# A change to a kernel

A Trainium2 kernel in Tile for eight cores. Each change is traced through the code before it is run; then its result is given, and at the end why.

## The inputs

From the reference program:

~~~python
D_MODEL = 2048
BATCH = 1
SEQ = 256
DEPTH = 2
CHUNK = 64
D_MIX = D_MODEL
SSD_HEAD_DIM = 64
SSD_INNER = D_MIX // 2
SSD_HEADS = SSD_INNER // SSD_HEAD_DIM
SSD_GROUPS = 2
SSD_STATE = 128
SSD_CONV = 4
ATT_HEAD_DIM = 64
ATT_HEADS = (D_MIX // 4) // ATT_HEAD_DIM
ATT_KV_HEADS = 2
WINDOW = 128
WIN_CHUNKS = WINDOW // CHUNK
POOL_DIM = D_MIX // 4
POOL_WINDOWS = (2, 4, 8, 16)
POOL_GROUPS = len(POOL_WINDOWS)
POOL_GROUP_DIM = POOL_DIM // POOL_GROUPS
D_FF = 5632
FFN_CONV = 3
EPS = 1e-6
Z_COLS = SSD_INNER
XBC_COLS = SSD_INNER + 2 * SSD_GROUPS * SSD_STATE
DT_COLS = SSD_HEADS
Q_COLS = ATT_HEADS * ATT_HEAD_DIM
KV_COLS = ATT_KV_HEADS * ATT_HEAD_DIM
IN_COLS = Z_COLS + XBC_COLS + DT_COLS + Q_COLS + 2 * KV_COLS + POOL_DIM
MIX_OUT = SSD_INNER + Q_COLS + POOL_DIM
kernel_name = "hybrid_ssd_swa_pool_sandwich"
_drawn_inputs = setup_float32
def setup_float32(seed: int = 0) -> dict:
    key = jax.random.key(0)
    ks = jax.random.split(key, 24)
    f32 = jnp.float32
    nrm = lambda k, shape, sc: jax.random.normal(k, shape, f32) * sc
    dt0 = jnp.exp(jax.random.uniform(ks[5], (DEPTH, SSD_HEADS), f32, np.log(1e-3), np.log(1e-1)))
    return {
        "x": jax.random.normal(ks[0], (BATCH, SEQ, D_MODEL), f32),
        "norm_mix_pre": 1.0 + nrm(ks[1], (DEPTH, D_MODEL), 0.05),
        "w_in": nrm(ks[2], (DEPTH, D_MODEL, IN_COLS), D_MODEL ** -0.5),
        "conv_w": nrm(ks[3], (DEPTH, SSD_CONV, XBC_COLS), SSD_CONV ** -0.5),
        "conv_b": nrm(ks[4], (DEPTH, XBC_COLS), 0.01),
        "dt_bias": dt0 + jnp.log(-jnp.expm1(-dt0)),
        "a_log": jnp.log(jax.random.uniform(ks[6], (DEPTH, SSD_HEADS), f32, 1.0, 16.0)),
        "d_skip": 1.0 + nrm(ks[7], (DEPTH, SSD_HEADS), 0.1),
        "ssd_norm": 1.0 + nrm(ks[8], (DEPTH, SSD_INNER), 0.05),
        "attn_sinks": nrm(ks[9], (DEPTH, ATT_HEADS), 1.0),
        "pool_w": nrm(ks[10], (DEPTH, POOL_GROUPS, POOL_GROUP_DIM, POOL_GROUP_DIM), POOL_GROUP_DIM ** -0.5),
        "pool_scale": 1.0 + nrm(ks[11], (DEPTH, POOL_DIM), 0.1),
        "w_out": nrm(ks[12], (DEPTH, MIX_OUT, D_MODEL), MIX_OUT ** -0.5),
        "norm_mix_post": 1.0 + nrm(ks[13], (DEPTH, D_MODEL), 0.05),
        "norm_ffn_pre": 1.0 + nrm(ks[14], (DEPTH, D_MODEL), 0.05),
        "ffn_up": nrm(ks[15], (DEPTH, D_MODEL, 2 * D_FF), D_MODEL ** -0.5),
        "ffn_conv_w": nrm(ks[16], (DEPTH, FFN_CONV, 2 * D_FF), FFN_CONV ** -0.5),
        "ffn_conv_b": nrm(ks[17], (DEPTH, 2 * D_FF), 0.01),
        "ffn_down": nrm(ks[18], (DEPTH, D_FF, D_MODEL), D_FF ** -0.5),
        "norm_ffn_post": 1.0 + nrm(ks[19], (DEPTH, D_MODEL), 0.05),
    }
def setup_float32(seed=0):
    import zlib
    import numpy as np
    out = dict(_drawn_inputs(seed))
    spreads = {}
    factors = {'conv_b': 4.257, 'attn_sinks': 4.812, 'ffn_conv_b': 4.865}
    for name, (base, spread) in spreads.items():
        noise = np.random.default_rng([zlib.crc32(name.encode()), seed]).standard_normal(out[name].shape)
        drawn = base * np.exp(spread * noise) if base else spread * noise
        out[name] = __import__('jax').numpy.asarray(drawn.astype(out[name].dtype))
    for name, factor in factors.items():
        out[name] = (out[name] * factor).astype(out[name].dtype)
    return out
def setup_inputs():
    return {k: jnp.asarray(v).astype(jnp.bfloat16) for k, v in setup_float32(0).items()}
~~~

## The kernel

This version passes the check below. Parts that the changes do not touch are left out, as marked.

~~~python
import numpy as np
import ml_dtypes
import concourse.bass as bass
from concourse import mybir
BF = mybir.dt.bfloat16
F32 = mybir.dt.float32
I32 = mybir.dt.int32
ALU = mybir.AluOpType
ACTF = mybir.ActivationFunctionType
AX = mybir.AxisListType
NC8 = 8
KT = 16
HT = 128
OT = 16
NEG = -1.0e30
EPS = 1e-6
ALL8 = ("core_a", "core_b", "hbm")
def input_shard_spec():
    return {
        "ffn_down": (None, ALL8, None),
# ... lines 21 to 28 left out
def _tables():
# ... lines 30 to 32 left out
    negm = np.where(p[:, None] <= p[None, :], 0.0, NEG).astype(np.float32)
    cf = np.concatenate([ident, tri, np.ones((128, 128), np.float32), negm], axis=1)
    cb = np.concatenate([ident, np.ones((128, 128), np.float32)], axis=1).astype(ml_dtypes.bfloat16)
    pf = np.zeros((8, 128, 384 + 128), np.float32)
    pb = np.zeros((8, 128, 384), np.float32)
    for c in range(8):
        slope = 2.0 ** (-8.0 * (c + 1) / 8.0)
        for T in range(2):
# ... lines 41 to 46 left out
            if T == 0:
                pf[c, :, 0:128] = b
            else:
                pf[c, :, 128:384] = b
        r = np.arange(8)
        pf[c, 0:8, 384:512] = (r // 4 == c // 4)[:, None].astype(np.float32)
# ... lines 53 to 56 left out
        P = np.where((s <= t) & (s > t - win), 1.0 / cnt, 0.0) - (s == t)
        pb[c, :, 0:128] = P[0:128, 0:128]
        pb[c, :, 128:256] = P[0:128, 128:256]
        pb[c, :, 256:384] = P[128:256, 128:256]
    return cf, cb, pf, pb.astype(ml_dtypes.bfloat16)
def kernel(tc, ins, outs):
# ... lines 63 to 71 left out
    ga = nc.s_assert_within(pida >> 2, 0, 1, skip_runtime_bounds_check_because="partition_id is below 8")
    gg = nc.s_assert_within(pidg >> 2, 0, 1, skip_runtime_bounds_check_because="partition_id is below 8")
    gs = nc.s_assert_within(pid >> 2, 0, 1, skip_runtime_bounds_check_because="partition_id is below 8")
    gh = nc.s_assert_within(pid >> 1, 0, 3, skip_runtime_bounds_check_because="partition_id is below 8")
    V, S, T_, G = nc.vector, nc.scalar, nc.tensor, nc.gpsimd
    from contextlib import ExitStack
    es = ExitStack()
    with es:
        cpool = es.enter_context(tc.sbuf_pool(name="const", bufs=1))
        wpool = es.enter_context(tc.sbuf_pool(name="wts", bufs=1))
        xp = es.enter_context(tc.sbuf_pool(name="xchg", bufs=1))
        sp = es.enter_context(tc.sbuf_pool(name="work", bufs=2))
        st = es.enter_context(tc.sbuf_pool(name="stat", bufs=2))
        pmm = es.enter_context(tc.psum_pool(name="pmm", bufs=4))
        psm = es.enter_context(tc.psum_pool(name="psm", bufs=4))
        def mm_tile(dt=F32, shape=(128, 512)):
# ... lines 88 to 93 stand in the diff
        cf = cpool.tile([128, 512], F32, name="cf")
        pf = cpool.tile([128, 512], F32, name="pf")
        pb = cpool.tile([128, 384], BF, name="pb")
        rN = cpool.tile([128, 128], BF, name="rN")
        r2 = cpool.tile([64, 128], BF, name="r2")
        rF = sp.tile([8, 1408], BF, name="rF", tag="so")
        srow = cpool.tile([1, 16], BF, name="srow")
# ... lines 101 to 108 stand in the diff
        norms = ("norm_mix_pre", "norm_mix_post", "norm_ffn_pre", "norm_ffn_post")
        cw = ins["conv_w"].rearrange("l t c -> (l t) c")
        offs_a = (pida * 128, ga * 128 + 1024, ga * 128 + 1280)
        offs_g = (pidg * 128, gg * 128 + 1024, gg * 128 + 1280)
        def nrow(D, i):
            D(rN[32 * i:32 * i + 32, :], ins[norms[i]].rearrange("l (k p) -> (l k) p", p=128))
        nrow(DA, 0)
        for j in range(3):
            DA(r2[8 * j:8 * j + 8, :], cw[:, bass.ds(offs_a[j], 128)])
        DA(cf[:], cf_d[:])
        for j in range(3):
            DG(r2[24 + 2 * j:26 + 2 * j, :], ins["conv_b"][:, bass.ds(offs_g[j], 128)])
        for i in range(1, 4):
            nrow(DG, i)
        DG(r2[30:32, :], ins["ssd_norm"][:, :])
        DG(r2[32:34, 64:128], ins["pool_scale"][:, :])
        for i, (nm, n) in enumerate((("dt_bias", 4), ("a_log", 4), ("d_skip", 4), ("attn_sinks", 2))):
            DG(srow[0:1, 4 * i:4 * i + n], ins[nm].rearrange("l h -> (l h)").unsqueeze(0))
        DG(pf[:], pf_d[bass.ds(pidg, 1), :, :].rearrange("o p f -> (o p) f"))
        DG(pb[:], pb_d[bass.ds(pidg, 1), :, :].rearrange("o p f -> (o p) f"))
        for h in range(2):
            DG(xo[OT * h:OT * h + OT, :], ins["x"][0, bass.ds(pidg * OT + h * HT, OT), :])
        FFC = ((0, 0, 704), (704, 5632 + 640, 64), (768, 5632, 640))
        fw = ins["ffn_conv_w"].rearrange("l t c -> (l t) c")
        for d0, s0, n in FFC:
            DG(rF[0:6, d0:d0 + n], fw[:, bass.ds(pidg * 704 + s0, n)])
            DG(rF[6:8, d0:d0 + n], ins["ffn_conv_b"][:, bass.ds(pidg * 704 + s0, n)])
        Wl = []
        bulk = []
        def wdma(dst, src, depth):
            i = nc.sync.dma_start(dst, src)
            if depth and len(bulk) >= depth:
# ... lines 141 to 148 stand in the diff
                t = dst if dst is not None else wpool.tile([128, KT, n], BF, name=f"w_{name}", tag=f"w_{name}")
                st_ = KT // parts
                for i in range(parts):
                    wdma(t[:, i * st_:(i + 1) * st_, c0:c0 + n], win[:, i * st_:(i + 1) * st_, bass.ds(off, n)], dep)
                return t
            g = gs
            W["x"] = col("x", pid * 128 + 1024, 128)
            if l == 0:
                nc.sync.dma_start(xt[1][:], ins["x"][0, HT:2 * HT, :])
            vud = wpool.tile([128, KT, 194], BF, name="w_vud", tag="w_vud")
            W["B"] = col("B", g * 128 + 2048, 128)
            col("dt", pid * 2 + 2560, 2, dst=vud, c0=192, parts=1)
            W["C"] = col("C", g * 128 + 2304, 128)
            col("v", g * 64 + 3216, 64, dst=vud, c0=0, parts=2)
            col("u", gh * 128 + 3344, 128, dst=vud, c0=64)
            W["vud"] = vud
            qk = wpool.tile([128, KT, 128], BF, name="w_qk", tag="w_qk")
            col("q", pid * 64 + 2576, 64, dst=qk, c0=0, parts=2)
            col("k", g * 64 + 3088, 64, dst=qk, c0=64, parts=2)
            W["qk"] = qk
            W["z"] = col("z", pid * 128, 128)
# ... lines 170 to 177 stand in the diff
                wdma(wo[1][64:128, c], ins["w_out"][l, bass.ds(pid * 64 + 1536, 64), c], dep)
            for i in range(2):
# ... lines 180 to 185 stand in the diff
                t = wpool.tile([128, 2, 1408], BF, name=f"w_up{k}", tag=f"w_up{k}")
                for d0, s0, n in FFC:
# ... lines 188 to 193 stand in the diff
                t = wpool.tile([128, 2048], BF, name=f"w_dn{k}", tag=f"w_dn{k}")
                for i in range(2):
                    c = slice(1024 * i, 1024 * i + 1024)
# ... lines 197 to 205 stand in the diff
        scf = cpool.tile([128, 16], F32, name="scf")
        nega = cpool.tile([128, 4], F32, name="nega")
        dg = [cpool.tile([128, 12, 128], BF, name=f"diag{l}") for l in range(2)]
        def gcol(nm, l):
            return pcN[:, nm * 32 + l * 16:nm * 32 + l * 16 + 16]
        def make_diag(l):
            for j in range(3):
                for t in range(4):
                    c = 8 * j + 4 * l + t
                    V.tensor_scalar(dg[l][:, 4 * j + t, :], identb, pc2[:, c:c + 1], None, op0=ALU.mult)
        ps = sm_tile(BF, (128, 32))
        T_.transpose(ps[:], rN[0:32, :], identb[0:32, 0:32])
        V.tensor_copy(pcN[:, 0:32], ps[:])
        def params_mix():
            ps = sm_tile(BF, (128, 34))
            T_.transpose(ps[:], r2[0:34, :], identb[0:34, 0:34])
            V.tensor_copy(pc2[:], ps[:])
            make_diag(0)
            ps = sm_tile(F32, (128, 16))
            T_.matmul(ps[:, 0:14], onesb[0:1, :], srow[0:1, 0:14], start=True, stop=True)
            for hd in range(2):
                T_.matmul(ps[64 * hd:64 * hd + 64, 14:16], onesb[0:1, 0:64],
                          srow[0:1, 8 + hd:12:2], start=True, stop=True)
            V.tensor_copy(scf[:], ps[:])
            S.activation(nega[:], scf[:, 4:8], ACTF.Exp)
        def params_rest():
            ps = sm_tile(BF, (128, 128))
            T_.transpose(ps[:], rN[:], identb)
            V.tensor_copy(pcN[:, 32:128], ps[:, 32:128])
            ps = sm_tile(BF, (128, 11, 8))
            for j in range(11):
                T_.transpose(ps[:, j, :], rF[:, 128 * j:128 * j + 128], identb[0:8, 0:8])
            V.tensor_copy(pcF[:], ps[:])
            make_diag(1)
            ps = sm_tile(BF, (128, KT, 2 * OT))
            for k in range(KT):
# ... lines 242 to 250 stand in the diff
            V.memset(raw[j][:, 0:3], 0.0)
        xbc = [cpool.tile([128, 3, HT], BF, name=f"xbc{h}") for h in range(2)]
        kT = cpool.tile([64, 256], BF, name="kT")
        vu = [cpool.tile([128, 192], BF, name=f"vu{h}") for h in range(2)]
        xdt = [cpool.tile([128, 2, 64], BF, name=f"xdt{h}") for h in range(2)]
        la = [cpool.tile([128, 2], F32, name=f"la{h}") for h in range(2)]
# ... lines 257 to 292 stand in the diff
                for i in range(4):
                    k = 4 * k4 + i
                    T_.transpose(ps[:, i * 128:(i + 1) * 128], xt[h][:, k * 128:(k + 1) * 128], identb)
                for i in range(4):
                    k = 4 * k4 + i
                    o = hC[h][:, k, :]
                    i_ = ps[:, i * 128:(i + 1) * 128]
                    if i % 2:
                        V.tensor_scalar(o, i_, pcN[:, k:k + 1], None, op0=ALU.mult)
# ... lines 302 to 310 stand in the diff
            nsem[0] += 1
            return s
        def a2a(h, src):
            s = next_sem()
            inc = cc.remote_dma_broadcast_einops(rA[h][:], src[:], remote_sem=s, rearrange="R p S f -> S p R f")
            cc.wait_inc(s, inc, acquire=[rA[h][:]])
        def ag(h, src):
            s = next_sem()
            inc = cc.remote_dma_broadcast_einops(rG[h][:], src[:], remote_sem=s, repeat="R p k t -> S p R k t")
            cc.wait_inc(s, inc, acquire=[rG[h][:]])
        def sigmoid(x, shape):
            sg = sp.tile(list(shape), F32, name="sg", tag=f"sg{shape[1]}")
            x_ = x if len(x.shape) == 3 else x.unsqueeze(1)
            S.activation(sg[:], x_, ACTF.Exp, scale=-1.0)
# ... lines 325 to 335 stand in the diff
                    if l:
                        T_.matmul(ps[:].rearrange("p (r t) -> p r t", r=8), w[:, k, :], rG[h][:, :, k, :],
                                  start=(k == 0), stop=(k == KT - 1))
# ... lines 339 to 352 stand in the diff
            V.scalar_tensor_tensor(ab[:], xb[:], -1.0, xb[:], op0=ALU.mult, op1=ALU.min)
            e = st.tile([128, 2], F32, name="e", tag="e")
            S.activation(e[:], ab[:], ACTF.Exp)
            S.activation(e[:], e[:], ACTF.Ln, bias=1.0)
            dtv = st.tile([128, 2], F32, name="dtv", tag="dtv")
# ... lines 358 to 363 stand in the diff
            T_.matmul(pcum[:], trif, la[h][:], start=(h == 0), stop=True)
            V.tensor_scalar(ncum[h][:], pcum[:], -1.0, None, op0=ALU.mult)
            prow = sm_tile(F32, (128, 2, 128))
            for hd in range(2):
# ... lines 368 to 382 stand in the diff
                            dtv[:].unsqueeze(2).to_broadcast([128, 2, 64]), op=ALU.mult)
            M = []
# ... lines 385 to 402 stand in the diff
                    T_.matmul(py[64 * hd:64 * hd + 64, :], xdt[sblk][:, hd, :], M[sblk][:, hd, :],
# ... lines 404 to 486 stand in the diff
                for i in range(4):
                    k = 4 * k4 + i
                    T_.matmul(ps[:, i * 128:(i + 1) * 128], W["o"][1][:, k * 128:(k + 1) * 128], cat[:], start=True, stop=False)
# ... lines 490 to 495 stand in the diff
            if k4 % 2:
                V.tensor_copy(o, i_)
            else:
                S.activation(o, i_, ACTF.Copy)
        def norm_step(l, h, which, last=False):
            gpost = gcol(1 if which == 0 else 3, l)
# ... lines 502 to 522 stand in the diff
                return pcF[:, j, 3 * l + t:3 * l + t + 1]
            if h:
                corr = st.tile([128, 11, 2], F32, name="corr", tag="corr")
                ctmp = st.tile([128, 11], F32, name="ctmp", tag="ctmp")
                w0 = pcF[:, :, 3 * l]
                w1 = pcF[:, :, 3 * l + 1]
                V.tensor_tensor(corr[:, :, 0], halo[:, :, 1], w1, op=ALU.mult)
                V.tensor_tensor(ctmp[:], halo[:, :, 0], w0, op=ALU.mult)
# ... lines 531 to 616 stand in the diff
~~~

## The check

Each version is built for the chip and then run in the instruction-level simulator with its race detector on. The run must end, and the outputs must be finite and agree with the reference within bounds. A version can fail by a data race, a semaphore race, a deadlock, NaN or inf, wrong values, a read of memory that it has not written, or a refusal by the build. The simulator fills memory that was never written with NaN and refuses most reads of bytes that still belong to an earlier tile. Tile gives a tile its slot at its first write; tiles of one tag take their slots in the order in which the code first writes them, while other ready work may be reordered; a deadlock over slots is found when the kernel is built. The race detector takes semaphore waits and drains, with what follows from them, as order. Queue order serves between TensorE's matmuls and transposes, except in the row-tile case below; on another engine it does not order a compute instruction's write after an earlier compute instruction's read, whatever the distance. It also counts as data races, when nothing orders them, two engines on one PSUM bank and 32-partition quadrant, reads included; two matmuls from different row tiles of one tiling mode into one bank and quadrant; and two Pool instructions in which different Q7 cores both read or both write the same 16 partitions, the cores being counted from each operand's start partition. A wait on an engine's compute instruction covers its earlier compute instructions. Most reads of SBUF or PSUM bytes last written under another tensor's name are refused, padding included.

## Change 1, to the kernel above

~~~diff
--- before.py
+++ after.py
@@ -88,6 +88,14 @@
             return pmm.tile(list(shape), dt, name="mm", tag="mm")
         def sm_tile(dt=F32, shape=(128, 512)):
             return psm.tile(list(shape), dt, name="sm", tag="sm")
+        rA = [xp.tile([128, 8, KT * OT], BF, name=f"rA{h}") for h in range(2)]
+        rG = [xp.tile([128, 8, KT, OT], BF, name=f"rG{h}") for h in range(2)]
+        rS = [xp.tile([8, HT], F32, name=f"rS{h}") for h in range(2)]
+        hC = [xp.tile([128, KT, HT], BF, name=f"hC{h}") for h in range(2)]
+        cc = es.enter_context(tc.collective(
+            replica_groups=[list(range(8))],
+            shared_outs=[t[:] for t in rA + rG + rS + hC], sems=20))
+        S.preload_act_table_set("natural_log_exp_and_others")
         xt = [sp.tile([128, 2048], BF, name=f"xt{h}", tag="send") for h in range(2)]
         xo = sp.tile([2 * OT, 2048], BF, name="xo", tag="so")
         cb = cpool.tile([128, 256], BF, name="cb")
@@ -101,8 +109,8 @@
         identb, onesb = cb[:, 0:128], cb[:, 128:256]
         identf, trif, onesf, negm = (cf[:, i * 128:(i + 1) * 128] for i in range(4))
         V.memset(r2[32:34, :], 0.0)
-        magic = cpool.tile([128, 16], I32, name="magic")
-        V.memset(magic[:], 0x5F3759E0)
+        epst = cpool.tile([128, 1], F32, name="epst")
+        V.memset(epst[:], EPS)
         nc.sync.dma_start(xt[0][:], ins["x"][0, 0:HT, :])
         DA, DG = nc.scalar.dma_start, G.dma_start
         DA(cb[:], cb_d[:])
@@ -141,8 +149,9 @@
                 tc.add_manual_dep(i.ins, bulk[-depth], mybir.DependencyInfo(
                     mybir.DependencyClass.Sync, mybir.DependencyReason.DATA), reason="bulk load depth")
             bulk.append(i.ins.name)
-        def load_weights(l):
+        def load_in(l):
             W = {}
+            Wl.append(W)
             win = ins["w_in"][l, :, :].rearrange("(k p) c -> p k c", p=128)
             dep = 3 if l else 0
             def col(name, off, n, dst=None, c0=0, parts=4):
@@ -170,8 +179,9 @@
             pw = wpool.tile([128, 64], BF, name="w_pw", tag="w_pw")
             wdma(pw[:], ins["pool_w"][l, 0, :, :], dep)
             W["pw"] = pw
+        def load_o(l):
+            W, dep = Wl[l], 3
             wo = [wpool.tile([128, 2048], BF, name=f"w_o{i}", tag=f"w_o{i}") for i in range(2)]
-            dep = 3
             for i in range(2):
                 c = slice(1024 * i, 1024 * i + 1024)
                 wdma(wo[1][0:64, c], ins["w_out"][l, bass.ds(pid * 64 + 1024, 64), c], dep)
@@ -180,6 +190,8 @@
                 c = slice(1024 * i, 1024 * i + 1024)
                 wdma(wo[0][:, c], ins["w_out"][l, bass.ds(pid * 128, 128), c], dep)
             W["o"] = wo
+        def load_up(l):
+            W, dep = Wl[l], 3
             up = ins["ffn_up"][l, :, :].rearrange("(k p) c -> p k c", p=128)
             ups = []
             for k in range(0, KT, 2):
@@ -188,6 +200,8 @@
                     wdma(t[:, :, d0:d0 + n], up[:, k:k + 2, bass.ds(pid * 704 + s0, n)], dep)
                 ups.append(t)
             W["up"] = ups
+        def load_dn(l):
+            W, dep = Wl[l], 3
             dns = []
             for k in range(6):
                 n = 128 if k < 5 else 64
@@ -197,9 +211,10 @@
                     wdma(t[0:n, c], ins["ffn_down"][l, 128 * k:128 * k + n, c], dep)
                 dns.append(t)
             W["dn"] = dns
-            Wl.append(W)
-        load_weights(0)
-        S.preload_act_table_set("natural_log_exp_and_others")
+        load_in(0)
+        load_o(0)
+        load_up(0)
+        load_dn(0)
         pcN = cpool.tile([128, 128], F32, name="pcN")
         pc2 = cpool.tile([128, 34], F32, name="pc2")
         pcF = cpool.tile([128, 11, 8], F32, name="pcF")
@@ -242,9 +257,6 @@
                 T_.transpose(ps[:, k, :], xo[:, k * 128:(k + 1) * 128], identb[0:2 * OT, 0:2 * OT])
             for h in range(2):
                 V.tensor_copy(xres[h][:], ps[:, :, OT * h:OT * h + OT])
-        rA = [xp.tile([128, 8, KT * OT], BF, name=f"rA{h}") for h in range(2)]
-        rG = [xp.tile([128, 8, KT, OT], BF, name=f"rG{h}") for h in range(2)]
-        rS = [xp.tile([8, HT], F32, name=f"rS{h}") for h in range(2)]
         xres = [cpool.tile([128, KT, OT], F32, name=f"xres{h}") for h in range(2)]
         raw = [cpool.tile([128, 3 + 256], BF, name=f"raw{j}") for j in range(3)]
         for j in range(3):
@@ -257,36 +269,25 @@
         laB = [cpool.tile([128, 2, 128], F32, name=f"laB{h}") for h in range(2)]
         ncum = [cpool.tile([128, 2], F32, name=f"ncum{h}") for h in range(2)]
         halo = cpool.tile([128, 11, 2], F32, name="halo")
-        def newton_rsqrt(ss, n, shape, scale, name):
-            P, F = shape
-            v = st.tile([P, F], F32, name=f"v_{name}", tag=f"v_{name}")
-            V.tensor_scalar(v[:], ss, scale, EPS, op0=ALU.mult, op1=ALU.add)
-            y = st.tile([P, F], F32, name=f"y_{name}", tag=f"y_{name}")
-            t = st.tile([P, F], F32, name=f"t_{name}", tag=f"t_{name}")
-            V.tensor_scalar(t[:].bitcast(I32), v[:].bitcast(I32), 1, -1, op0=ALU.arith_shift_right, op1=ALU.bitwise_xor)
-            V.tensor_tensor(y[:].bitcast(I32), t[:].bitcast(I32), magic[0:P, 0:F], op=ALU.add)
-            for _ in range(2):
-                V.tensor_tensor(t[:], y[:], y[:], op=ALU.mult)
-                V.scalar_tensor_tensor(t[:], t[:], -0.5, v[:], op0=ALU.mult, op1=ALU.mult)
-                V.scalar_tensor_tensor(y[:], t[:], 1.5, y[:], op0=ALU.add, op1=ALU.mult)
+        def rsqrt(ss, shape, scale, name):
+            y = st.tile(list(shape), F32, name=f"y_{name}", tag=f"y_{name}")
+            S.activation(y[:], ss, ACTF.Ln, scale=scale, bias=epst[0:shape[0], :])
+            S.activation(y[:], y[:], ACTF.Exp, scale=-0.5)
             return y
         def bk(ap):
             return ap.unsqueeze(2).to_broadcast([128, KT, OT])
         def bt(ap):
             return ap.unsqueeze(1).to_broadcast([128, KT, OT])
-        def col_stats(src, name):
-            sq = st.tile([128, KT, OT], BF, name=f"sq_{name}", tag="sq")
-            S.activation(sq[:], src, ACTF.Square)
+        def col_sum(sq):
             ps = sm_tile(F32, (128, OT))
             for k in range(KT):
                 T_.matmul(ps[:], onesb, sq[:, k, :], start=(k == 0), stop=(k == KT - 1))
-            return newton_rsqrt(ps[:], OT, (128, OT), 1.0 / 2048, "c")
-        hC = [xp.tile([128, KT, HT], BF, name=f"hC{h}") for h in range(2)]
+            return ps
         for h in range(2):
             junk = hC[h][:].rearrange("p k t -> p (k t)")
             ssx = st.tile([128, 1], F32, name="ssx", tag="ssx")
             S.activation(junk, xt[h][:], ACTF.Square, accum_out=ssx[:])
-            r = newton_rsqrt(ssx[:], 1, (128, 1), 1.0 / 2048, "x")
+            r = rsqrt(ssx[:], (128, 1), 1.0 / 2048, "x")
             V.tensor_scalar(xt[h][:], xt[h][:], r[:], None, op0=ALU.mult)
             for k4 in range(4):
                 ps = sm_tile(BF, (128, 512))
@@ -302,9 +303,6 @@
                     else:
                         S.activation(o, i_, ACTF.Copy, scale=pcN[:, k:k + 1])
         params_mix()
-        cc = es.enter_context(tc.collective(
-            replica_groups=[list(range(8))],
-            shared_outs=[t[:] for t in rA + rG + rS + hC], sems=20))
         nsem = [0]
         def next_sem():
             s = cc.sems[nsem[0]]
@@ -325,11 +323,11 @@
             S.activation(sg[:], sg[:], ACTF.Ln, bias=1.0)
             S.activation(sg[:], sg[:], ACTF.Exp, scale=-1.0)
             return sg
-        def mixer_in(l, h):
+        def mixer(l, h):
             W = Wl[l]
             c0, c1 = HT * h, HT * (h + 1)
-            if l:
-                V.tensor_copy(hC[h][:].rearrange("p k (r t) -> p k r t", r=8), rG[h][:].rearrange("p r k t -> p k r t"))
+            nk = HT * (h + 1)
+            sink = scf[:, 12 + l:13 + l]
             def proj(w):
                 ps = mm_tile(F32, (128, HT))
                 for k in range(KT):
@@ -339,14 +337,17 @@
                     else:
                         T_.matmul(ps[:], w[:, k, :], hC[h][:, k, :], start=(k == 0), stop=(k == KT - 1))
                 return ps
-            conv = []
             for j, nm in enumerate(("x", "B", "C")):
                 ps = proj(W[nm])
-                V.tensor_copy(raw[j][:, 3 + c0:3 + c1], ps[:])
+                if l and j == 0:
+                    for i in range(2):
+                        V.tensor_copy(hC[h][:, 8 * i:8 * i + 8, :].rearrange("p k (r t) -> p k r t", r=8),
+                                      rG[h][:, :, 8 * i:8 * i + 8, :].rearrange("p r k t -> p k r t"))
+                S.activation(raw[j][:, 3 + c0:3 + c1], ps[:], ACTF.Copy)
+                yield 1.05, 0.0, True
             psv = mm_tile(F32, (128, 194))
             for k in range(KT):
                 T_.matmul(psv[:], hC[h][:, k, :], W["vud"][:, k, :], start=(k == 0), stop=(k == KT - 1))
-            V.tensor_copy(vu[h][:], psv[:, 0:192])
             xb = st.tile([128, 2], F32, name="xb", tag="xb")
             V.tensor_tensor(xb[:], psv[:, 192:194], scf[:, 2 * l:2 * l + 2], op=ALU.add)
             ab = st.tile([128, 2], F32, name="ab", tag="ab")
@@ -358,6 +359,23 @@
             V.scalar_tensor_tensor(dtv[:], xb[:], 0.0, e[:], op0=ALU.max, op1=ALU.add)
             V.scalar_tensor_tensor(la[h][:], dtv[:], -1.0, nega[:, 2 * l:2 * l + 2], op0=ALU.mult, op1=ALU.mult)
             V.tensor_copy(laB[h][:], la[h][:].unsqueeze(2).to_broadcast([128, 2, 128]))
+            S.activation(vu[h][:], psv[:, 0:192], ACTF.Copy)
+            yield 1.6, 0.0, False
+            xb3 = sp.tile([128, 3, HT], F32, name="xb3", tag="xb3")
+            for j in range(3):
+                ps = sm_tile(F32, (128, HT))
+                for t in range(4):
+                    T_.matmul(ps[:], dg[l][:, 4 * j + t, :], raw[j][:, c0 + t:c0 + t + HT], start=(t == 0), stop=(t == 3))
+                V.tensor_scalar(xb3[:, j, :], ps[:], pc2[:, 24 + 2 * j + l:25 + 2 * j + l], -40.0, op0=ALU.add, op1=ALU.max)
+            sg = sigmoid(xb3[:], (128, 3, HT))
+            V.tensor_tensor(xbc[h][:], xb3[:], sg[:], op=ALU.mult)
+            xsT, Ct = xbc[h][:, 0, :], xbc[h][:, 2, :]
+            yield 0.8, 0.0, True
+            pqk = proj(W["qk"])
+            qT = sp.tile([64, HT], BF, name="qT", tag="qT")
+            V.tensor_copy(qT[:], pqk[0:64, :])
+            S.activation(kT[:, c0:c1], pqk[64:128, :], ACTF.Copy)
+            yield 1.05, 0.0, False
             pcum = sm_tile(F32, (128, 2))
             if h:
                 T_.matmul(pcum[:], onesf, la[0][:], start=True, stop=False)
@@ -368,15 +386,34 @@
                 if h:
                     T_.matmul(prow[:, hd, :], laB[0][:, hd, :], onesf, start=True, stop=False)
                 T_.matmul(prow[:, hd, :], laB[h][:, hd, :], trif, start=(h == 0), stop=True)
-            xb3 = sp.tile([128, 3, HT], F32, name="xb3", tag="xb3")
-            for j in range(3):
-                ps = sm_tile(F32, (128, HT))
-                for t in range(4):
-                    T_.matmul(ps[:], dg[l][:, 4 * j + t, :], raw[j][:, c0 + t:c0 + t + HT], start=(t == 0), stop=(t == 3))
-                V.tensor_scalar(xb3[:, j, :], ps[:], pc2[:, 24 + 2 * j + l:25 + 2 * j + l], -40.0, op0=ALU.add, op1=ALU.max)
-            sg = sigmoid(xb3[:], (128, 3, HT))
-            V.tensor_tensor(xbc[h][:], xb3[:], sg[:], op=ALU.mult)
-            xsT, Ct = xbc[h][:, 0, :], xbc[h][:, 2, :]
+            arg = sp.tile([128, 2, HT], F32, name="arg", tag="arg")
+            V.tensor_tensor(arg[:], prow[:], negm.unsqueeze(1).to_broadcast([128, 2, 128]), op=ALU.add)
+            decs = []
+            for sblk in range(h + 1):
+                dec = sp.tile([128, 2, HT], F32, name="dec", tag=f"dec{sblk}")
+                src = arg if sblk == h else prow
+                for hd in range(2):
+                    S.activation(dec[:, hd, :], src[:, hd, :], ACTF.Exp, bias=ncum[sblk][:, hd:hd + 1])
+                decs.append(dec)
+            cat = sp.tile([128, HT], BF, name="cat", tag="cat")
+            pS = sm_tile(F32, (128, 256))
+            T_.matmul(pS[:, 0:nk], qT[:], kT[:, 0:nk], start=True, stop=True)
+            s = sp.tile([128, 256], F32, name="s", tag="s")
+            bias = pf[:, 0:128] if h == 0 else pf[:, 128:384]
+            V.scalar_tensor_tensor(s[:, 0:nk], pS[:, 0:nk], 0.125, bias, op0=ALU.mult, op1=ALU.add)
+            yield 1.2, 0.0, True
+            pz = proj(W["z"])
+            if l == 0 and h == 1:
+                load_in(1)
+            nm = st.tile([128, 1], F32, name="nm", tag="nm")
+            V.tensor_reduce(nm[:], s[:, 0:nk], axis=AX.X, op=ALU.max)
+            V.tensor_scalar(nm[:], nm[:], sink, -1.0, op0=ALU.max, op1=ALU.mult)
+            den = st.tile([128, 1], F32, name="den", tag="den")
+            p = s
+            S.activation(p[:, 0:nk], s[:, 0:nk], ACTF.Exp, bias=nm[:], accum_out=den[:])
+            es_ = st.tile([128, 1], F32, name="es", tag="es")
+            S.activation(es_[:], sink, ACTF.Exp, bias=nm[:])
+            yield 1.05, 0.4, False
             px = sm_tile(BF, (128, 128))
             T_.transpose(px[:], xsT, identb)
             V.tensor_tensor(xdt[h][:], px[:].rearrange("p (h c) -> p h c", h=2),
@@ -385,18 +422,21 @@
             for sblk in range(h + 1):
                 pcb = sm_tile(F32, (128, HT))
                 T_.matmul(pcb[:], xbc[sblk][:, 1, :], Ct, start=True, stop=True)
-                dec = sp.tile([128, 2, HT], F32, name="dec", tag="dec")
-                if sblk == h:
-                    arg = sp.tile([128, 2, HT], F32, name="arg", tag="arg")
-                    V.tensor_tensor(arg[:], prow[:], negm.unsqueeze(1).to_broadcast([128, 2, 128]), op=ALU.add)
-                    src = arg
-                else:
-                    src = prow
-                for hd in range(2):
-                    S.activation(dec[:, hd, :], src[:, hd, :], ACTF.Exp, bias=ncum[sblk][:, hd:hd + 1])
                 m = sp.tile([128, 2, HT], BF, name=f"M{sblk}", tag=f"M{sblk}")
-                V.tensor_tensor(m[:], dec[:], pcb[:].unsqueeze(1).to_broadcast([128, 2, HT]), op=ALU.mult)
+                V.tensor_tensor(m[:], decs[sblk][:], pcb[:].unsqueeze(1).to_broadcast([128, 2, HT]), op=ALU.mult)
                 M.append(m)
+            zc = sp.tile([128, HT], F32, name="zc", tag="zc")
+            V.tensor_scalar(zc[:], pz[:], -40.0, None, op0=ALU.max)
+            sg = sigmoid(zc[:], (128, 1, HT))
+            pp = sm_tile(F32, (128, HT))
+            if h:
+                T_.matmul(pp[:], vu[0][:, 64:192], pb[:, 128:256], start=True, stop=False)
+                T_.matmul(pp[:], vu[1][:, 64:192], pb[:, 256:384], start=False, stop=True)
+            else:
+                T_.matmul(pp[:], vu[0][:, 64:192], pb[:, 0:128], start=True, stop=True)
+            ppb = sp.tile([128, HT], BF, name="ppb", tag="ppb")
+            S.activation(ppb[:], pp[:], ACTF.Copy)
+            yield 0.4, 0.4, False
             py = sm_tile(F32, (128, HT))
             for hd in range(2):
                 for sblk in range(h + 1):
@@ -404,83 +444,50 @@
                               start=(sblk == 0), stop=(sblk == h))
             yv = sp.tile([128, HT], F32, name="yv", tag="yv")
             V.scalar_tensor_tensor(yv[:], xsT, scf[:, 14 + l:15 + l], py[:], op0=ALU.mult, op1=ALU.add)
-            pz = proj(W["z"])
-            zc = sp.tile([128, HT], F32, name="zc", tag="zc")
-            V.tensor_scalar(zc[:], pz[:], -40.0, None, op0=ALU.max)
-            sg = sigmoid(zc[:], (128, 1, HT))
             sz = sp.tile([128, HT], F32, name="sz", tag="sz")
             V.tensor_tensor(sz[:], zc[:], sg[:, 0, :], op=ALU.mult)
             yg = sp.tile([128, HT], F32, name="yg", tag="yg")
             V.tensor_tensor(yg[:], sz[:], yv[:], op=ALU.mult)
             sq = sp.tile([128, HT], BF, name="sqy", tag="sqy")
             S.activation(sq[:], yg[:], ACTF.Square)
+            yield 0.3, 0.6, False
             pss = sm_tile(F32, (1, HT))
             T_.matmul(pss[:], onesb[:, 0:1], sq[:], start=True, stop=True)
             ssr = sp.tile([1, HT], F32, name="ssr", tag="ssr")
             V.tensor_copy(ssr[:], pss[:])
-            s = next_sem()
-            inc = cc.remote_dma_broadcast_einops(rS[h][:], ssr[:], remote_sem=s, repeat="R p f -> S (R p) f")
-            cc.wait_inc(s, inc, acquire=[rS[h][:]])
-            pqk = proj(W["qk"])
-            qT = sp.tile([64, HT], BF, name="qT", tag="qT")
-            V.tensor_copy(qT[:], pqk[0:64, :])
-            V.tensor_copy(kT[:, c0:c1], pqk[64:128, :])
-            return dict(yg=yg, qT=qT)
-        def mixer_out(l, h, d):
-            W = Wl[l]
-            sink = scf[:, 12 + l:13 + l]
-            c0, c1 = HT * h, HT * (h + 1)
-            nk = HT * (h + 1)
-            cat = sp.tile([128, HT], BF, name="cat", tag="cat")
-            pS = sm_tile(F32, (128, 256))
-            T_.matmul(pS[:, 0:nk], d["qT"][:], kT[:, 0:nk], start=True, stop=True)
-            s = sp.tile([128, 256], F32, name="s", tag="s")
-            bias = pf[:, 0:128] if h == 0 else pf[:, 128:384]
-            V.scalar_tensor_tensor(s[:, 0:nk], pS[:, 0:nk], 0.125, bias, op0=ALU.mult, op1=ALU.add)
-            nm = st.tile([128, 1], F32, name="nm", tag="nm")
-            V.tensor_reduce(nm[:], s[:, 0:nk], axis=AX.X, op=ALU.max)
-            V.tensor_scalar(nm[:], nm[:], sink, -1.0, op0=ALU.max, op1=ALU.mult)
-            den = st.tile([128, 1], F32, name="den", tag="den")
-            p = sp.tile([128, 256], F32, name="p", tag="p")
-            S.activation(p[:, 0:nk], s[:, 0:nk], ACTF.Exp, bias=nm[:], accum_out=den[:])
-            es_ = st.tile([128, 1], F32, name="es", tag="es")
-            S.activation(es_[:], sink, ACTF.Exp, bias=nm[:])
+            sem = next_sem()
+            inc = cc.remote_dma_broadcast_einops(rS[h][:], ssr[:], remote_sem=sem, repeat="R p f -> S (R p) f")
+            cc.wait_inc(sem, inc, acquire=[rS[h][:]])
+            pm = sm_tile(F32, (128, HT))
+            T_.matmul(pm[64:128, :], W["pw"][:], ppb[:], start=True, stop=True)
+            V.tensor_scalar(cat[64:128, :], pm[64:128, :], pc2[64:128, 32 + l:33 + l], None, op0=ALU.mult)
             V.tensor_tensor(den[:], den[:], es_[:], op=ALU.add)
             V.reciprocal(den[:], den[:])
             pbf = sp.tile([128, 256], BF, name="pbf", tag="pbf")
             V.tensor_scalar(pbf[:, 0:nk], p[:, 0:nk], den[:], None, op0=ALU.mult)
-            po = sm_tile(F32, (64, HT))
+            yield 0.2, 0.4, False
             ppt = sm_tile(BF, (128, 2, HT))
             for b in range(h + 1):
                 T_.transpose(ppt[:, b, :], pbf[:, 128 * b:128 * b + 128], identb)
             pT = sp.tile([128, 2, HT], BF, name="pT", tag="pT")
             V.tensor_copy(pT[:, 0:h + 1, :], ppt[:, 0:h + 1, :])
+            yield 0.2, 0.4, False
+            po = sm_tile(F32, (64, HT))
             for b in range(h + 1):
                 T_.matmul(po[:], vu[b][:, 0:64], pT[:, b, :], start=(b == 0), stop=(b == h))
             V.tensor_copy(cat[0:64, :], po[:])
-            pp = sm_tile(F32, (128, HT))
-            if h:
-                T_.matmul(pp[:], vu[0][:, 64:192], pb[:, 128:256], start=True, stop=False)
-                T_.matmul(pp[:], vu[1][:, 64:192], pb[:, 256:384], start=False, stop=True)
-            else:
-                T_.matmul(pp[:], vu[0][:, 64:192], pb[:, 0:128], start=True, stop=True)
-            ppb = sp.tile([128, HT], BF, name="ppb", tag="ppb")
-            V.tensor_copy(ppb[:], pp[:])
-            pm = sm_tile(F32, (128, HT))
-            T_.matmul(pm[64:128, :], W["pw"][:], ppb[:], start=True, stop=True)
-            V.tensor_scalar(cat[64:128, :], pm[64:128, :], pc2[64:128, 32 + l:33 + l], None, op0=ALU.mult)
-            return cat, None
-        def mixer_fin(l, h, d, cat, gm):
-            W = Wl[l]
+            yield 0.2, 2.5, False
             pt = sm_tile(F32, (128, 1))
             T_.matmul(pt[:], rS[h][:], pf[0:8, 384:385], start=True, stop=True)
-            r = newton_rsqrt(pt[:], 1, (128, 1), 1.0 / 512, "s")
+            r = rsqrt(pt[:], (128, 1), 1.0 / 512, "s")
             rB = sp.tile([128, 128], F32, name="rB", tag="rB")
             V.tensor_copy(rB[:], r[:].to_broadcast([128, 128]))
+            yield 0.1, 0.8, False
             pr_ = sm_tile(F32, (128, HT))
             T_.matmul(pr_[:], rB[:], identf, start=True, stop=True)
             yn = sp.tile([128, HT], BF, name="yn", tag="yn")
-            V.scalar_tensor_tensor(yn[:], d["yg"][:], pc2[:, 30 + l:31 + l], pr_[:], op0=ALU.mult, op1=ALU.mult)
+            V.scalar_tensor_tensor(yn[:], yg[:], pc2[:, 30 + l:31 + l], pr_[:], op0=ALU.mult, op1=ALU.mult)
+            yield 0.3, 0.4, False
             send = sp.tile([128, 8, KT, OT], BF, name="send", tag="send")
             for k4 in range(4):
                 ps = mm_tile(F32, (128, 512))
@@ -490,6 +497,9 @@
                     T_.matmul(ps[:, i * 128:(i + 1) * 128], W["o"][0][:, k * 128:(k + 1) * 128], yn[:], start=False, stop=True)
                 evac(send, k4, ps)
             a2a(h, send[:].rearrange("p s k t -> p s (k t)"))
+            if l == 0 and h == 1:
+                load_o(1)
+            yield 2.1, 4.0, False
         def evac(send, k4, ps):
             o = send[:, :, 4 * k4:4 * k4 + 4, :].rearrange("p s k t -> p k s t")
             i_ = ps[:].rearrange("p (k s t) -> p k s t", k=4, s=8)
@@ -502,21 +512,31 @@
             pm = sm_tile(F32, (128, KT, OT))
             for r in range(8):
                 T_.matmul(pm[:].rearrange("p k t -> p (k t)"), identb, rA[h][:, r, :], start=(r == 0), stop=(r == 7))
-            r1 = col_stats(pm[:], "a")
+            sq = st.tile([128, KT, OT], BF, name="sq", tag="sq")
+            S.activation(sq[:], pm[:], ACTF.Square)
             mg = sp.tile([128, KT, OT], F32, name="mg", tag="mg")
             V.tensor_tensor(mg[:], pm[:], bk(gpost), op=ALU.mult)
+            yield 1.1, 0.4, False
+            ps = col_sum(sq)
+            r1 = rsqrt(ps[:], (128, OT), 1.0 / 2048, "c")
             V.tensor_tensor(mg[:], mg[:], bt(r1[:]), op=ALU.mult)
             V.tensor_tensor(xres[h][:], xres[h][:], mg[:], op=ALU.add)
             if last:
+                yield 0.5, 1.6, False
                 return
             gpre = gcol(2, l) if which == 0 else gcol(0, l + 1)
-            r2 = col_stats(xres[h][:], "b")
+            sq = st.tile([128, KT, OT], BF, name="sq", tag="sq")
+            S.activation(sq[:], xres[h][:], ACTF.Square)
             xg = sp.tile([128, KT, OT], F32, name="mg", tag="mg")
             V.tensor_tensor(xg[:], xres[h][:], bk(gpre), op=ALU.mult)
+            yield 0.5, 2.2, False
+            ps = col_sum(sq)
+            r2 = rsqrt(ps[:], (128, OT), 1.0 / 2048, "c")
             hs = sp.tile([128, KT, OT], BF, name="hs", tag="hs")
             V.tensor_tensor(hs[:], xg[:], bt(r2[:]), op=ALU.mult)
             ag(h, hs)
-        def ffn_up(l, h):
+            yield 0.5, 4.0, True
+        def ffn(l, h):
             W = Wl[l]
             hT = rG[h]
             def w(t, j):
@@ -531,86 +551,105 @@
                 V.tensor_tensor(corr[:, :, 0], corr[:, :, 0], ctmp[:], op=ALU.add)
                 V.tensor_tensor(corr[:, :, 1], halo[:, :, 1], w0, op=ALU.mult)
             act = [sp.tile([128, HT], BF, name=f"act{i}", tag=f"act{i}") for i in range(6)]
-            def tile_conv(j):
+            def tile_conv(j, c):
                 ps = mm_tile(F32, (128, HT))
                 for k in range(KT):
                     T_.matmul(ps[:].rearrange("p (r t) -> p r t", r=8), W["up"][k // 2][:, k % 2, 128 * j:128 * j + 128],
                               hT[:, :, k, :], start=(k == 0), stop=(k == KT - 1))
-                c = sp.tile([128, HT], F32, name="c", tag="cv", bufs=4)
-                S.activation(c[:], ps[:], ACTF.Identity, scale=w(2, j), bias=pcF[:, j, 6 + l:7 + l])
+                S.activation(c, ps[:], ACTF.Identity, scale=w(2, j), bias=pcF[:, j, 6 + l:7 + l])
                 V.scalar_tensor_tensor(c[:, 1:HT], ps[:, 0:HT - 1], w(1, j), c[:, 1:HT], op0=ALU.mult, op1=ALU.add)
                 V.scalar_tensor_tensor(c[:, 2:HT], ps[:, 0:HT - 2], w(0, j), c[:, 2:HT], op0=ALU.mult, op1=ALU.add)
                 if h:
                     V.tensor_tensor(c[:, 0:2], c[:, 0:2], corr[:, j, :], op=ALU.add)
                 else:
                     V.tensor_copy(halo[:, j, :], ps[:, HT - 2:HT])
-                return c
-            for i in range(5):
-                cg = tile_conv(i)
-                cv = tile_conv(6 + i)
-                gl = sp.tile([128, HT], F32, name="gl", tag="gl")
-                S.activation(gl[:], cg[:], ACTF.Gelu_apprx_tanh)
-                V.tensor_tensor(act[i][:], gl[:], cv[:], op=ALU.mult)
-            c = tile_conv(5)
-            gl = sp.tile([128, HT], F32, name="gl", tag="gl")
-            S.activation(gl[0:64, :], c[0:64, :], ACTF.Gelu_apprx_tanh)
-            cv = sp.tile([64, HT], F32, name="cv5", tag="cv5")
-            V.tensor_copy(cv[:], c[64:128, :])
-            V.tensor_tensor(act[5][0:64, :], gl[0:64, :], cv[:], op=ALU.mult)
-            return act
-        def ffn_down(l, h, act):
-            W = Wl[l]
+            for b in range(3):
+                cg = sp.tile([128, 2, HT], F32, name="cg", tag="cg")
+                cv = sp.tile([128, 2, HT], F32, name="cv", tag="cv")
+                for i in range(2):
+                    tile_conv(2 * b + i, cg[:, i, :])
+                    yield 1.05, 0.0, True
+                V.tensor_scalar(cg[:], cg[:], -7.0, None, op0=ALU.max) if b < 2 else [
+                    V.tensor_scalar(cg[:, 0, :], cg[:, 0, :], -7.0, None, op0=ALU.max),
+                    V.tensor_copy(cv[0:64, 1, :], cg[64:128, 1, :]),
+                    V.tensor_scalar(cg[0:64, 1, :], cg[0:64, 1, :], -7.0, None, op0=ALU.max)]
+                u = sp.tile([128, 2, HT], F32, name="u", tag="u")
+                if b < 2:
+                    views = [(cg[:], u[:])]
+                else:
+                    views = [(cg[:, 0, :], u[:, 0, :]), (cg[0:64, 1, :], u[0:64, 1, :])]
+                for x_, u_ in views:
+                    S.activation(u_, x_, ACTF.Square)
+                    V.tensor_scalar(u_, u_, 0.0713548162726, 1.59576912161, op0=ALU.mult, op1=ALU.add)
+                    V.tensor_tensor(u_, u_, x_, op=ALU.mult)
+                    S.activation(u_, u_, ACTF.Exp, scale=-1.0)
+                    S.activation(u_, u_, ACTF.Ln, bias=1.0)
+                    S.activation(u_, u_, ACTF.Exp, scale=-1.0)
+                for i in range(2):
+                    j = 2 * b + i
+                    n = 128
+                    if j < 5:
+                        tile_conv(6 + j, cv[:, i, :])
+                        yield 1.05, 0.0, True
+                    else:
+                        n = 64
+                    V.tensor_tensor(cv[0:n, i, :], cv[0:n, i, :], cg[0:n, i, :], op=ALU.mult)
+                    V.tensor_tensor(act[j][0:n, :], cv[0:n, i, :], u[0:n, i, :], op=ALU.mult)
+            if l == 0 and h == 1:
+                load_up(1)
             send = sp.tile([128, 8, KT, OT], BF, name="send", tag="send")
-            for k4 in range(4):
-                ps = mm_tile(F32, (128, 512))
-                for i in range(4):
-                    k = 4 * k4 + i
-                    for f in range(6):
-                        n = 128 if f < 5 else 64
-                        T_.matmul(ps[:, i * 128:(i + 1) * 128], W["dn"][f][0:n, k * 128:(k + 1) * 128], act[f][0:n, :],
-                                  start=(f == 0), stop=(f == 5))
-                evac(send, k4, ps)
+            pss = [mm_tile(F32, (128, 512)) for _ in range(4)]
+            for fs in ((0, 1, 2, 3), (4, 5)):
+                for k4 in range(4):
+                    for i in range(4):
+                        k = 4 * k4 + i
+                        for f in fs:
+                            n = 128 if f < 5 else 64
+                            T_.matmul(pss[k4][:, i * 128:(i + 1) * 128], W["dn"][f][0:n, k * 128:(k + 1) * 128], act[f][0:n, :],
+                                      start=(f == 0), stop=(f == 5))
+                    if fs[0] == 4:
+                        evac(send, k4, pss[k4])
+                if fs[0] == 0:
+                    yield 4.2, 0.0, False
             a2a(h, send[:].rearrange("p s k t -> p s (k t)"))
+            if l == 0 and h == 1:
+                load_dn(1)
+            yield 2.1, 4.0, False
         def final(h):
             so = sp.tile([OT, 2048], BF, name="so", tag="so")
             for q in range(4):
                 ps = sm_tile(F32, (OT, 512))
                 for i in range(4):
                     T_.transpose(ps[:, i * 128:(i + 1) * 128], xres[h][:, 4 * q + i, :], identf)
-                V.tensor_copy(so[:, 512 * q:512 * q + 512], ps[:])
+                if q % 2:
+                    V.tensor_copy(so[:, 512 * q:512 * q + 512], ps[:])
+                else:
+                    S.activation(so[:, 512 * q:512 * q + 512], ps[:], ACTF.Copy)
             rO = hC[h][:].rearrange("p k t -> p (k t)")
-            s = next_sem()
-            inc = cc.remote_dma_broadcast_einops(rO, so[:], remote_sem=s, repeat="R p f -> S (R p) f")
-            cc.wait_inc(s, inc, acquire=[rO])
+            sem = next_sem()
+            inc = cc.remote_dma_broadcast_einops(rO, so[:], remote_sem=sem, repeat="R p f -> S (R p) f")
+            cc.wait_inc(sem, inc, acquire=[rO])
             nc.sync.dma_start(outs[0][0, HT * h:HT * (h + 1), :], rO)
-        def mixer_rest(l, h, d):
-            cat, _ = mixer_out(l, h, d)
-            mixer_fin(l, h, d, cat, None)
-        dA = mixer_in(0, 0)
-        dB = mixer_in(0, 1)
-        mixer_rest(0, 0, dA)
-        params_rest()
-        mixer_rest(0, 1, dB)
-        load_weights(1)
-        norm_step(0, 0, 0)
-        norm_step(0, 1, 0)
-        a = ffn_up(0, 0)
-        ffn_down(0, 0, a)
-        norm_step(0, 0, 1)
-        b = ffn_up(0, 1)
-        ffn_down(0, 1, b)
-        dA = mixer_in(1, 0)
-        norm_step(0, 1, 1)
-        mixer_rest(1, 0, dA)
-        dB = mixer_in(1, 1)
-        norm_step(1, 0, 0)
-        mixer_rest(1, 1, dB)
-        norm_step(1, 1, 0)
-        a = ffn_up(1, 0)
-        ffn_down(1, 0, a)
-        norm_step(1, 0, 1, last=True)
-        final(0)
-        b = ffn_up(1, 1)
-        ffn_down(1, 1, b)
-        norm_step(1, 1, 1, last=True)
-        final(1)
+        def half(h):
+            for l in range(2):
+                yield from mixer(l, h)
+                if l == 0 and h == 0:
+                    params_rest()
+                yield from norm_step(l, h, 0)
+                yield from ffn(l, h)
+                yield from norm_step(l, h, 1, last=(l == 1))
+            final(h)
+        gens = [half(0), half(1)]
+        ready, bulky, pe = [0.0, 0.0], [True, True], 0.0
+        while any(g is not None for g in gens):
+            live = [i for i in range(2) if gens[i] is not None]
+            i = min(live, key=lambda i: (max(ready[i], pe), bulky[i], ready[i], i))
+            t0 = max(ready[i], pe)
+            try:
+                cost, lat, nb = next(gens[i])
+            except StopIteration:
+                gens[i] = None
+                continue
+            pe = t0 + cost
+            ready[i] = pe + lat
+            bulky[i] = nb
~~~

### Trace

**1. The diff, hunk by hunk.**
- `rA`, `rG`, `rS`, `hC` and `cc` are made first, and the activation table preload moves up.
- `magic` becomes `epst` [128,1] F32, memset to EPS.
- `load_weights` splits into `load_in`, `load_o`, `load_up` and `load_dn`, all in `wpool` with bufs=1. The layer 1 loads are called from inside half 1.
- The Newton rsqrt becomes Ln then Exp. `col_stats` becomes `col_sum`.
- `mixer_in`, `mixer_out` and `mixer_fin` become one generator `mixer(l, h)` with 16 yields. Tags `dec0`/`dec1` replace `dec`, and `p = s` drops a tag.
- `norm_step` becomes a generator: 3 yields, or 2 when `last`.
- `ffn_up` and `ffn_down` become the generator `ffn`, with tags `cg`, `cv`, `u`, a Gelu built from Exp and Ln, and four `pss` banks held over a yield.
- `final` sends half of its evacuations to ScalarE.
- The fixed call order becomes `half(0)` and `half(1)`, interleaved by a cost loop.

**2. Collective and semaphores.** Each half uses rS, a2a, ag, a2a, ag in layer 0, then rS, a2a, ag, a2a in layer 1, then one in `final`. That is 10 per half and 20 in all, which matches `sems=20`. Each semaphore is used once. Can a peer overwrite `rG[h]` while it is being read? A peer's next `ag` follows its receipt of this core's `a2a` on the same half. That send depends on every product that read `rG[h]`. This closes.

**3. Space in SBUF, in bytes per partition.**
- `wts`: 20480 + 6208 + 128 + 8192 + 45056 + 24576 = 104640.
- `xchg`: 8192 + 8192 + 1024 + 8192 = 25600.
- `const`: 21984 with 32-byte padding.
- `work`: 28416 × 2 = 56832.
- `stat`: 1056 × 2 = 2112.

The sum is 211168. The Trainium skill's SBUF page gives 224 KiB less 16 KiB of descriptor scratch, which is about 208 KiB. The total fits with 1824 bytes to spare. PSUM stays at 4 + 4 banks.

**4. New arithmetic.** `S.activation(y[:], ss, ACTF.Ln, scale=scale, bias=epst[0:shape[0], :])` reads bytes set by `V.memset(epst[:], EPS)`. In the Gelu, `cg` is clamped at -7, so u = -7·(1.596 + 0.0714·49) ≈ -35.6. Exp(35.6) is about 3e15 and finite, and Ln and Exp(-·) follow. For large positive x, Exp gives 0, Ln(1) gives 0 and the result is 1. This closes.

**5. Weights replaced early.** `load_in(1)` runs after `pz` of layer 0, half 1, yet `W["pw"]` of layer 0 is read later by the `pm` matmul. Does the layer 1 load overwrite it? `w_pw` has one slot, and its release depends on all accessors, including that matmul. The matmul needs nothing from layer 1. The load simply waits, so this closes.

**6. The cost loop, start of layer 0.** The key is `(max(ready[i], pe), bulky[i], ready[i], i)`. At 0, half 0 runs its x step and pe = 1.05. Half 1 then has the smaller `ready`. The halves alternate through x, B and C until pe = 6.3. Half 0 does `vud` and conv (8.7), then half 1 does the same (11.1). Half 1's conv reads `raw[j][:, 128:131]`, written by half 0's earlier steps. Half 0 runs qk and cumulative (13.35), then half 1 (15.6). Half 1 reads `la[0]`, `laB[0]`, `ncum[0]` and `kT[:, 0:128]`, all written by then. Mixer sharing closes for layer 0.

**7. The rest of the layer 0 mixer.** z: half 0 ends at 16.65, half 1 at 17.7. Later small steps alternate with half 0 first, so `xdt[0]` and `vu[0]` precede half 1's reads. The send step of half 0 runs 24.9 to 27.0, ready at 31.0. Half 1 runs 27.0 to 29.1, ready at 33.1.

**8. The layer 0 norm step.** Half 0: n1 31.0–32.1, n2 33.0 (ready 35.2), n3 35.2–35.7, ready 39.7. Half 1: n1 33.1–34.2, n2 34.6–35.1 (ready 37.3), n3 37.3–37.8, ready 41.8. Both halves are bulky after n3.

**9. The FFN of layer 0, first trips.** Half 0 runs `tile_conv(0)` from 39.7 to 40.75 and `tile_conv(1)` to 41.8. Half 1 is then ready at 41.8. If the floating-point tie goes to half 0, it adds one further tile and pe = 42.85. Half 1 then has the smaller `ready` and runs. So half 1 enters `ffn(0, 1)` with at most three of half 0's eleven tiles traced.

**10. What half 1 does on entering.** Is anything from half 0 needed at once? Before any yield the body runs:

`V.tensor_tensor(corr[:, :, 0], halo[:, :, 1], w1, op=ALU.mult)`
`V.tensor_tensor(ctmp[:], halo[:, :, 0], w0, op=ALU.mult)`

Both read all 11 rows of `halo`. The only writer is `V.tensor_copy(halo[:, j, :], ps[:, HT - 2:HT])` in half 0's `tile_conv(j)`. Its order of j is 0, 1, 6, 7, 2, 3, 8, 9, 4, 5, 10. At this point only j = 0, 1 and possibly 6 are written. Rows 2 to 5 and 7 to 10 have never been written. `halo` is a `cpool` tile with no memset and no earlier user in the code.

**11. Could dependency tracking repair it?** A dependency comes from accesses traced before the read. Half 0's remaining writes are traced after the `corr` read, so they become writes that wait for it. No schedule puts them first. The old order finished `ffn_up(0, 0)` before `ffn_up(0, 1)`; the loop has no such gate. The time gap between the halves is about 2.1, while half 0 needs 11 × 1.05 = 11.55. Rounding cannot change the result.

**12. Other places, briefly.** `pss` holds all four `pmm` banks across `yield 4.2, 0.0, False`. A send step of the other half in that gap would be a slot risk. In layer 0, half 1 is bulky when half 0 yields there, so half 0 takes the tie and evacuates. Layer 1 was not traced this far, because step 10 comes first.

**13. Weighing.** The certain fault is the `halo` read by half 1 in layer 0, on every core and every schedule. The bytes are unwritten and hold the simulator's NaN fill, which would also spread through `corr` into `c[:, 0:2]`. The read itself comes first. The forecast is a read of never-written memory, with a NaN report as the alternative label.

Verdict before the run: it reads memory that it has not written, or goes out of bounds (chance of passing: 3 in 100).

### Result

The version read memory that it had not written, or went out of bounds.

~~~text
concourse.bass_interp.WorkerFailure: Worker process crashed during simulation: 1 (exit code 1), 2 (exit code 1), 3 (exit code 1), 4 (exit code 1), 5 (exit code 1), 6 (exit code 1), 7 (exit code 1), 8 (exit code 1)
Worker 1 raised RuntimeError: Attempt to read data for sbuf tensor halo_301 (id: 74) accessed memory that's partially uninitialized
(The other workers' errors are in this exception's `raised`, and on stderr.)
~~~

## Trying a fix

Step 10 found the fault: "halo_301" is the tile whose 11 rows half 1 reads for `corr` before half 0 has written all of them, hence "partially uninitialized". A repair has to read each row only after half 0's `tile_conv` of the same row. Separately, `((0, 1, 2, 3), (4, 5))` leaves four accumulation groups open in each `pss` bank: each later `start` clears the written-bits of the earlier groups, so their f = 4 matmul overwrites.

~~~diff
--- before.py
+++ after.py
@@ -112,4 +112,6 @@
         epst = cpool.tile([128, 1], F32, name="epst")
         V.memset(epst[:], EPS)
+        zerob = cpool.tile([128, 128], BF, name="zerob")
+        V.memset(zerob[:], 0.0)
         nc.sync.dma_start(xt[0][:], ins["x"][0, 0:HT, :])
         DA, DG = nc.scalar.dma_start, G.dma_start
@@ -542,13 +544,4 @@
             def w(t, j):
                 return pcF[:, j, 3 * l + t:3 * l + t + 1]
-            if h:
-                corr = st.tile([128, 11, 2], F32, name="corr", tag="corr")
-                ctmp = st.tile([128, 11], F32, name="ctmp", tag="ctmp")
-                w0 = pcF[:, :, 3 * l]
-                w1 = pcF[:, :, 3 * l + 1]
-                V.tensor_tensor(corr[:, :, 0], halo[:, :, 1], w1, op=ALU.mult)
-                V.tensor_tensor(ctmp[:], halo[:, :, 0], w0, op=ALU.mult)
-                V.tensor_tensor(corr[:, :, 0], corr[:, :, 0], ctmp[:], op=ALU.add)
-                V.tensor_tensor(corr[:, :, 1], halo[:, :, 1], w0, op=ALU.mult)
             act = [sp.tile([128, HT], BF, name=f"act{i}", tag=f"act{i}") for i in range(6)]
             def tile_conv(j, c):
@@ -561,5 +554,6 @@
                 V.scalar_tensor_tensor(c[:, 2:HT], ps[:, 0:HT - 2], w(0, j), c[:, 2:HT], op0=ALU.mult, op1=ALU.add)
                 if h:
-                    V.tensor_tensor(c[:, 0:2], c[:, 0:2], corr[:, j, :], op=ALU.add)
+                    V.scalar_tensor_tensor(c[:, 0:2], halo[:, j, :], w(0, j), c[:, 0:2], op0=ALU.mult, op1=ALU.add)
+                    V.scalar_tensor_tensor(c[:, 0:1], halo[:, j, 1:2], w(1, j), c[:, 0:1], op0=ALU.mult, op1=ALU.add)
                 else:
                     V.tensor_copy(halo[:, j, :], ps[:, HT - 2:HT])
@@ -602,4 +596,6 @@
             for fs in ((0, 1, 2, 3), (4, 5)):
                 for k4 in range(4):
+                    if fs[0] == 0:
+                        T_.matmul(pss[k4][:], zerob[:], W["dn"][0][:, 0:512], start=True, stop=False)
                     for i in range(4):
                         k = 4 * k4 + i
@@ -607,5 +603,5 @@
                             n = 128 if f < 5 else 64
                             T_.matmul(pss[k4][:, i * 128:(i + 1) * 128], W["dn"][f][0:n, k * 128:(k + 1) * 128], act[f][0:n, :],
-                                      start=(f == 0), stop=(f == 5))
+                                      start=False, stop=(f == 5))
                     if fs[0] == 4:
                         evac(send, k4, pss[k4])
~~~

Half 0 enters the FFN first and the cost loop keeps it ahead: by two or three tiles in layer 0 and about five in layer 1. So each `halo` row is written before half 1 reads it. One zero matmul per bank sets every written-bit, and the later matmuls only add. `zerob` takes 256 of the 1824 spare bytes, and the yields are unchanged. The remaining risk is a hidden fault in layer 1 or in a left-out line. Chance of passing: 77 in 100.

The patched version stopped with an error in the simulator.

~~~text
concourse.bass_interp.WorkerFailure: Worker process crashed during simulation: 1 (exit code 1), 2 (exit code 1), 3 (exit code 1), 4 (exit code 1), 5 (exit code 1), 6 (exit code 1), 7 (exit code 1), 8 (exit code 1)
Worker 1 raised RuntimeError: I-1774: start=False matmul into mm_1700 outside an open accumulation group in that PSUM bank (none started, already stopped, or the data belongs to another group): missing start=True?
(The other workers' errors are in this exception's `raised`, and on stderr.)
~~~

### A second try, on top of the first

The run shows that the first fault is gone and that the first patch fell short in the `pss` part: it shared one `start` per bank but kept four stops. If instructions and tiles share one counter, `mm_1700` is likely `pss[0]`, with its siblings up to 1703. The first pass then traces 4 × (1 + 16) = 68 matmuls, I-1704 to I-1771. In the second pass I-1772 and I-1773 are f = 4 and f = 5 of i = 0, and I-1773 carries `stop=(f == 5)`. I-1774 is f = 4 of i = 1 with `start=False`, in a bank whose only group is "already stopped". A repair has to stop each bank's group once, at its last matmul, f = 5 of i = 3. The zero matmul covers all 512 columns and stays the opener.

~~~diff
--- before.py
+++ after.py
@@ -603,5 +603,5 @@
                             n = 128 if f < 5 else 64
                             T_.matmul(pss[k4][:, i * 128:(i + 1) * 128], W["dn"][f][0:n, k * 128:(k + 1) * 128], act[f][0:n, :],
-                                      start=False, stop=(f == 5))
+                                      start=False, stop=(i == 3 and f == 5))
                     if fs[0] == 4:
                         evac(send, k4, pss[k4])
~~~

Each `pss` bank now holds one group: one start, 24 additions, and one stop before `evac` reads it. Under the assumed numbering the first pass already ran in such a group, so adding to a 128-column slice is accepted. Space, yields and slots are unchanged. What may still show is a fault that the crash hid: wrong values or a race in layer 1, in the final exchange, or in a left-out line. Chance of passing: 83 in 100.

The patched version passed the check.

The pass confirms row-wise `halo` reads and one group per `pss` bank; neither hunk was tested alone, and the patched version was not run on a chip. It cures both faults and keeps the two halves interleaved. It adds one zero matmul per bank, and half 1 now forms its correction with two Vector instructions in each `tile_conv`. "256 of the 1824 spare bytes" is false: about 1,200 were spare. Row order still rests on the loop's cost figures, as do `kT`, `raw`, `la` and `laB` between halves; a gate would secure them.

## Why change 1 failed

Dependencies come from traced order, by the language: a write traced after a read waits for it and can never supply it. The earlier kernel was protected by calling `ffn_up(0, 0)` before `ffn_up(0, 1)`, and likewise in layer 1.

The second fault has its own rule, from the Trainium skill's PSUM page: a start clears the written-bits of its whole bank in the quadrants written. Groups left open together in one bank and quadrant therefore cannot each bring their own start; here one start, on the bank's first matmul, serves all four. The first try's run shows that the simulator also takes a stop as closing the bank's group. On trn2 a stop has no observable effect by the same page, so the second try's hunk only satisfies the simulator's bookkeeping: the sums were already mended by the first try's single start. Before the change all six values of `f` ran for one `i` before the next start.

A chip would be harmed (not run): `corr` would take stale bytes into the first two columns of half 1.

The trace in hindsight. The forecast was right, and steps 9 to 11 decided it; their times and tile order recount correctly.

Step 3 is false in its sum. "`const`: 21984" should be 22496, so "The sum is 211168" should be 211680, and "1824 bytes to spare" should be about 1,200. The kernel still fits, and so does the patched version: `zerob` adds 256 bytes, while dropping `corr` and `ctmp` frees 320.

Step 12 looked at `pss` only for slots and missed a second fault, the four groups opened in one bank before f = 4, 5 arrive. No run shows its wrong values: the `halo` read stopped the changed kernel first, and the first try had already replaced the four starts.

To carry over. When a fixed call order becomes cost-driven generators, check each state tile shared between them: every writer must be traced before the read that needs it, because dependencies cannot order a read after writes traced later. When an accumulation loop is split, check that no group is left open while another group's start falls in the same PSUM bank and quadrant.
